# A change to a kernel

A Trainium2 kernel in raw Bass. Each change is traced through the code before it is run; then its result is given, and at the end why.

## The inputs

From the reference program:

~~~python
D_MODEL = 1024
BATCH = 1
SEQ = 256
DEPTH = 2
N_BRANCH = 4
A_HEADS = 4
A_HEAD_DIM = 128
A_WIDTH = A_HEADS * A_HEAD_DIM
IDX_HEADS = 4
IDX_DIM = 64
TOPK_MAX = 256
CB_WIDTH = 512
CB_CONV = 31
CC_WIDTH = 512
CC_CONV = 3
SB_HEADS = 4
SB_HEAD_DIM = 128
SB_WIDTH = SB_HEADS * SB_HEAD_DIM
D_FF = 2816
FFN_CONV = 3
ROPE_THETA = 500000.0
ROT_FRACTION_DIV = 4
BLOCK_Q = 128
NORM_EPS = 1e-6
SPLIT_SIZES = (A_WIDTH, A_WIDTH, A_WIDTH, IDX_HEADS * IDX_DIM, IDX_DIM, IDX_HEADS,
               2 * CB_WIDTH, 3 * CC_WIDTH, 3 * SB_WIDTH, N_BRANCH * D_MODEL)
N_IN = sum(SPLIT_SIZES)
N_A_LAYERS = (DEPTH + 1) // 2
N_B_LAYERS = DEPTH - N_A_LAYERS
HEAD_DIM = 64
N_HEADS = D_MODEL // HEAD_DIM
N_KV = 4
GQA_R = N_HEADS // N_KV
KV_DIM = N_KV * HEAD_DIM
NUM_BUCKETS = 32
MAX_DISTANCE = 2048
CMP_BLOCK = 32
CMP_STRIDE = 16
CMP_HIDDEN = 256
SEL_BLOCK = 64
SEL_TOPN = 8
SEL_Q_CHUNK = 16
FORCE_BONUS = 100.0
WIN = 256
BAND_BLOCK = 128
N_DIL = len(DILATIONS)
RMS_EPS = 1e-6
def setup_inputs(seed=0):
    out = dict(first_inputs(seed))
    for name, value in second_inputs(seed + 1).items():
        if name != "x":
            out[name + "_2"] = value
    return out
def setup_inputs(seed=0):
    import zlib
    import numpy as np
    out = dict(_drawn_inputs(seed))
    spreads = {}
    factors = {'g_qa': 6.286,
     'g_ka': 5.846,
     'cb_ln_b': 4.884,
     'norm_mix_2': 4.397,
     'a_b_gate_2': 5.842,
     'a_pe_k_2': 8.0,
     'a_pe_v_2': 3.044,
     'kv_norm_2': 6.677}
    for name, (base, spread) in spreads.items():
        noise = np.random.default_rng([zlib.crc32(name.encode()), seed]).standard_normal(out[name].shape)
        drawn = base * np.exp(spread * noise) if base else spread * noise
        out[name] = __import__('jax').numpy.asarray(drawn.astype(out[name].dtype))
    for name, factor in factors.items():
        out[name] = (out[name] * factor).astype(out[name].dtype)
    return out
~~~

## The kernel

This version passes the check below. Parts that the changes do not touch are left out, as marked.

~~~python
import math
from contextlib import ExitStack
import numpy as np
import concourse.bass as bass
from concourse import mybir
F32 = mybir.dt.float32
F32R = mybir.dt.float32r
I32 = mybir.dt.int32
ALU = mybir.AluOpType
ACT = mybir.ActivationFunctionType
AX = mybir.AxisListType
P = 128
D = 1024
S = 256
TT = S // P
KT = D // P
DEPTH = 2
HEADS = 4
WIDTH = 512
IDX_DIM = 64
TOPK = S // 4
LONG = 31
SHORT = 3
FF = 2816
FT = FF // P
EPS = 1e-6
# ... lines 27 to 30 left out
QH = 16
DH = 64
CMP_BLOCK = 32
# ... lines 34 to 39 left out
BUCKETS = 32
MAX_DISTANCE = 2048
SPAN = 384
W_Q, W_IDX, W_GLU, W_CC, W_SQ, W_SV, W_GATE = 0, 1536, 1860, 2884, 4420, 5444, 5956
IDX_COLS = 324
CB_GATE, CB_VALUE = W_GLU + WIDTH, W_GLU
CC_OUT, CC_GATE, CC_VALUE = W_CC, W_CC + WIDTH, W_CC + 2 * WIDTH
A_Q, A_KC, A_VC, A_KS, A_VS, A_KW, A_VW, A_GL = 0, 1024, 1280, 1536, 1792, 2048, 2304, 2560
UNIT = 2048
RAW_SLOTS, HIGH_SLOTS, LOW_SLOTS = 3, 4, 3
C_ID, C_ONE, C_MEAN, C_TRI, C_SNEG, C_SKEEP, C_CAUS, C_FREQ, C_CMP = (0, 128, 256, 384, 512, 640, 768, 896, 920)
C_QUAD = C_CMP + TT * CMP_N
C_COLS = C_QUAD + PER_GROUP
# ... lines 53 to 60 left out
PARAM_TILES = 3 * DEPTH + 1
def t5_bucket(dist):
    d = np.maximum(dist, 0)
    half = BUCKETS // 2
# ... lines 65 to 80 left out
    for at, half in ((0, 16), (16, 8)):
# ... lines 82 to 99 left out
def spread(ap, dim, n):
    dims = [list(x) for x in ap.ap]
    return bass.AP(ap.tensor, ap.offset, dims[:dim] + [[0, n]] + dims[dim:])
# ... lines 103 to 105 left out
    rows = np.zeros((PARAM_TILES * P, P), np.float32)
# ... lines 107 to 111 left out
        for at, name in ((M_GATE, "b_gate"), (M_MIX, "g_mix"), (M_FFN, "g_ffn"), (M_CB, "cb_conv_b"),
                         (M_LNG, "cb_ln_g"), (M_LNB, "cb_ln_b"), (M_CC, "cc_conv_w")):
            put(R_MISC(l) + at, a[name][l])
        put(R_FFC(l), a["ffn_conv_w"][l])
    for at, name in ((M2_MIX, "norm_mix_2"), (M2_FFN, "norm_ffn_2"), (M2_KV, "kv_norm_2"), (M2_PEK, "a_pe_k_2"),
                     (M2_PEV, "a_pe_v_2")):
# ... lines 118 to 130 left out
class Signal:
    def __init__(self, sem):
        self.sem, self.base = sem, 0
    def at(self, k):
        assert self.base + k > 0
        return self.base + k
    def close(self, n):
        self.base += n
class Stream:
    def __init__(self):
        self.units = []
# ... lines 142 to 147 stand in the diff
    return [(w[:, first + i * S:min(first + (i + 1) * S, last)], engines[i % len(engines)]) for i in range(n)]
def row_units(w, tiles, engines):
    return [(w[2 * i * P:2 * (i + 1) * P, :], engines[i % len(engines)]) for i in range(tiles // 2)]
def weight_units(a):
    u = []
    for l in range(DEPTH):
# ... lines 154 to 160 stand in the diff
            for third in (CC_GATE, CC_VALUE):
                u += column_units(w, third + i * S, third + (i + 1) * S, "PPPV"[2 * i + (third == CC_VALUE)])
# ... lines 163 to 166 left out
        def outs(name):
            return [(a[name][l][:, h * 512:(h + 1) * 512], "V") for h in range(2)]
        u += gates(2, "VVPP") + gates(1, "PVVV") + outs("w_oc")
# ... lines 170 to 176 stand in the diff
            w = a["a_w_in_2"][0]
# ... lines 178 to 197 stand in the diff
    ctx = ExitStack()
    with ctx:
        place = {}
        def sb(name, shape, dt=F32):
            place[name] = -(-nc.sbuf_base // 32) * 32
            return ctx.enter_context(nc.sbuf_tensor(name, shape, dt))
        def signal(name):
            return Signal(ctx.enter_context(nc.semaphore(name)))
# ... lines 206 to 212 left out
        cst = sb("cst", [P, C_COLS])
# ... lines 214 to 218 left out
        stat = sb("stat", [P, 160])
        WORK = 26624
# ... lines 221 to 227 stand in the diff
        def over(name, base, start, shape, dt=F32R):
            return nc.alloc_sbuf_tensor_at(name, [P] + shape, dt, offset=base + 4 * start)
        first_tiles = over("hT_first", at_h, 0, [2, 1, S])
        other_tiles = over("hT", at_h, 2 * S + LEAD_ROWS, [2, KT - 1, S])
        hT = [[(other_tiles[:, i, k - 1, :] if k else first_tiles[:, i, 0, :]) for k in range(KT)] for i in range(2)]
        def row_tile(v, k):
            return v[k] if isinstance(v, list) else v[:, k, :]
# ... lines 235 to 240 left out
        ident = cst[:, C_ID:C_ID + P]
# ... lines 242 to 250 left out
        def bank(b, n=1):
            return psum[:, b:b + n, :].rearrange("p a b -> p (a b)")
        stage_done = signal("stage_done")
        raw_landed = [ctx.enter_context(nc.semaphore(f"raw_landed{i}")) for i in range(RAW_SLOTS)]
        high_made = ctx.enter_context(nc.semaphore("high_made"))
        low_made = {"P": ctx.enter_context(nc.semaphore("low_made_pool")),
                    "V": ctx.enter_context(nc.semaphore("low_made_vector"))}
        unit_used = signal("unit_used")
        bank_full = signal("bank_full")
        bank_free = signal("bank_free")
# ... lines 261 to 266 stand in the diff
        rows_scaled = signal("rows_scaled")
# ... lines 268 to 300 left out
# ... lines 301 to 308 stand in the diff
        whole_split = signal("whole_split")
        ident_load = signal("ident_load")
# ... lines 311 to 344 left out
        stream = Stream()
        stream.units = [(n, kt, cols, e) for n, (kt, cols, e) in enumerate(unit_shapes)]
# ... lines 347 to 364 left out
        def v_link(ins):
            v_wait(v_done(ins))
# ... lines 367 to 375 left out
        def make_high(act, upto):
            while stream.high < min(upto, len(stream.units)):
                n = stream.high
                act.wait_ge(raw_landed[n % RAW_SLOTS], 16 * (n // RAW_SLOTS + 1))
                if n >= HIGH_SLOTS:
                    act.wait_ge(*stream.freed[n - HIGH_SLOTS])
                act.activation(part(whi, n, HIGH_SLOTS), part(raw, n, RAW_SLOTS), ACT.Copy).then_inc(high_made, 1)
                stream.high += 1
        def make_low(eng, n):
            eng.wait_ge(high_made, n + 1)
            if n >= LOW_SLOTS:
                eng.wait_ge(*stream.freed[n - LOW_SLOTS])
            eng.tensor_tensor(part(wlo, n, LOW_SLOTS), part(raw, n, RAW_SLOTS),
                              part(whi, n, HIGH_SLOTS).bitcast(F32), ALU.subtract).then_inc(stream.low[n][0], 1)
        vector_next = [0]
        def make_lows(dve, upto):
            for n in range(vector_next[0], upto):
                if stream.units[n][3] == "V":
                    make_low(dve, n)
# ... lines 395 to 400 stand in the diff
            stream.freed.append((event.sem, event.at(k)))
# ... lines 402 to 409 left out
# ... lines 410 to 422 stand in the diff
# ... lines 423 to 446 left out
        def inverse_root(dve, y, v, t, src, n_over, k):
            dve.tensor_scalar(v, src, n_over, EPS, ALU.mult, ALU.add).then_inc(variance_ready.sem, 1)
            dve.wait_ge(root_ready.sem, root_ready.at(k))
            v_link(dve.reciprocal(y, t))
            v_link(dve.tensor_tensor(t, v, y, ALU.mult))
            v_link(dve.tensor_tensor(t, t, y, ALU.mult))
            v_link(dve.tensor_scalar(t, t, -0.5, 1.5, ALU.mult, ALU.add))
            v_link(dve.tensor_tensor(y, y, t, ALU.mult))
        def square_root(act, v, t, k):
            act.wait_ge(variance_ready.sem, variance_ready.at(k))
            act.activation(t, v, ACT.Sqrt).then_inc(root_ready.sem, 1)
        def close_roots(n):
            variance_ready.close(n)
            root_ready.close(n)
# ... lines 461 to 464 left out
        root = stat[:, 4:4 + TT]
# ... lines 466 to 480 left out
        def sum_squares(dve):
            total = region(0, 512)
# ... lines 483 to 511 stand in the diff
                                  spread(root_row[:, :], 1, 2), ALU.mult).then_inc(whole_ready.sem, 1)
        def whole_high(act, dst, base, gain, b, turn=0):
# ... lines 514 to 519 left out
            ins.then_inc(whole_taken.sem, 1)
        def whole_low(dve, dst, base, gain, b, turn=0):
            dve.wait_ge(whole_taken.sem, whole_taken.at(4 * turn + b + 1))
            for j in range(2):
                ins = dve.scalar_tensor_tensor(row_tile(dst[1], 2 * b + j), bank(base + b)[:, j * S:(j + 1) * S],
                                               gain(2 * b + j), row_tile(dst[0], 2 * b + j).bitcast(F32),
                                               ALU.mult, ALU.subtract)
            ins.then_inc(whole_split.sem, 1)
        def whole_turned(pe, turn=0):
            pe.wait_ge(whole_split.sem, whole_split.at(4 * turn + 4))
        def close_turn(turns=1):
            rows_high.close(4)
            rows_low.close(1)
# ... lines 533 to 540 stand in the diff
            whole_split.close(4 * turns)
        def first_unit(pe, w, src, tiles, by_columns):
            wd = w[0].shape[2]
            for b in range(4):
                pe.wait_ge(rows_high.sem, rows_high.at(b + 1))
                for j, dst in enumerate(tiles):
                    for k in (2 * b, 2 * b + 1):
                        first = b == j == 0 and k == 0
                        if by_columns:
                            nc.tensor.matmul(dst, w[0][:, k, j * P:(j + 1) * P], src[0][:, k, :], start=first, stop=False)
                            nc.tensor.matmul(dst, w[1][:, k, j * P:(j + 1) * P], src[0][:, k, :], start=False, stop=False)
                        else:
                            nc.tensor.matmul(dst, src[0][:, k, j * P:(j + 1) * P], w[0][:, k, 0:wd], start=first, stop=False)
                            nc.tensor.matmul(dst, src[0][:, k, j * P:(j + 1) * P], w[1][:, k, 0:wd], start=False, stop=False)
            pe.wait_ge(rows_low.sem, rows_low.at(1))
            for j, dst in enumerate(tiles):
                for k in range(KT):
                    if by_columns:
                        mm = nc.tensor.matmul(dst, w[0][:, k, j * P:(j + 1) * P], src[1][:, k, :], start=False, stop=(j, k) == (len(tiles) - 1, KT - 1))
                    else:
                        mm = nc.tensor.matmul(dst, src[1][:, k, j * P:(j + 1) * P], w[0][:, k, 0:wd], start=False,
                                              stop=(j, k) == (len(tiles) - 1, KT - 1))
            return mm
# ... lines 564 to 568 left out
        def setup_stage(base, kind, gain):
# ... lines 570 to 578 left out
            def _(act):
                act.dma_start(cst[:, 0:2 * P], consts[:, 0:2 * P]).then_inc(ident_load.sem, 16)
                act.dma_start(first_gain[:, :], params[:, R_MISC(0) + M_MIX:R_MISC(0) + M_MIX + KT]) \
                   .then_inc(gain_load.sem, 16)
                for dst, src in soon:
                    load(act, dst, src)
                make_high(act, 1)
                act.wait_ge(gain_load.sem, gain_load.at(16))
                for b in range(4):
                    act.wait_ge(x_load[b].sem, x_load[b].at(16))
                    high_pair(act, raw_T[kind], gain, b)
                for b in range(4):
                    square_pair(act, b)
                make_high(act, 2)
                end(act)
            @block.tensor
            def _(pe):
                pe.wait_ge(ident_load.sem, ident_load.at(16))
                end(pe)
            @block.vector
            def _(dve):
                make_lows(dve, 1)
                for b in range(4):
                    low_pair(dve, raw_T[kind], gain, b)
                sum_squares(dve)
                make_lows(dve, 2)
                end(dve)
            close_stage()
            return base
        def load_distances(act):
            act.dma_start(onehot[0:BUCKETS + 1, :], onehots).then_inc(distance_load.sem, 16)
            act.wait_ge(bias_cleared.sem, bias_cleared.at(1))
            act.dma_start(work[0:BUCKETS, 24800:24800 + QH], a["rel_bias_2"]).then_inc(distance_load.sem, 16)
# ... lines 612 to 624 left out
        def add_columns_product(operand, nk, base, kind, gain):
# ... lines 626 to 660 left out
            def _(dve):
                begin(dve)
                make_lows(dve, n0 + count + 2)
                def add(b):
                    dve.wait_ge(unit_used.sem, unit_used.at(count + b))
                    dve.tensor_tensor(pair_of(x, b), pair_of(x, b), bank(base + b), ALU.add).then_inc(rows_added.sem, 1)
                add(0)
                for b in range(4):
                    if b < 3:
# ... lines 670 to 676 stand in the diff
# ... lines 677 to 679 left out
        def add_rows_product(lhsT, nk, base):
            n0, count = len(stream.freed), nk // 2
# ... lines 682 to 725 left out
        def ffn_up_stage(conv, turned, gain, tables=False, final=False):
# ... lines 727 to 733 left out
            RAW, up = 4, turned ^ 4
            def first_bank(n):
                return up + n % 4
            def tiles(n):
                return bank(first_bank(n)).rearrange("p (j s) -> p j s", j=2)
# ... lines 739 to 757 stand in the diff
# ... lines 758 to 772 left out
            def _(act):
# ... lines 774 to 784 left out
# ... lines 785 to 793 stand in the diff
# ... lines 794 to 811 left out
            def _(dve):
# ... lines 813 to 853 left out
                if tables:
                    dve.memset(work[0:BUCKETS + 1, 24800:24800 + QH], NEG).then_inc(bias_cleared.sem, 1)
# ... lines 856 to 877 stand in the diff
                low(pairs - 1)
# ... lines 879 to 894 left out
# ... lines 895 to 901 stand in the diff
        glu = region(0, 4, S + LONG - 1)
        qk = region(2048, TT, 1024)
        sig = [region(4096 + i * 512, 2, S) for i in range(2)]
        YT = [[over(f"branch{b}_{i}", at_work, 4096 + 2048 * b + 1024 * i, [4, S]) for i in range(2)] for b in range(3)]
# ... lines 906 to 928 left out
        score = region(24976, TT, S)
# ... lines 930 to 943 left out
        def mixer_stage(l, turned, norm_gain):
            n0, count, rows, RAW = len(stream.freed), 48, raw_T["mixer"], 4
            INDEX = (RAW, RAW + 1)
# ... lines 947 to 960 left out
            def _(pe):
# ... lines 962 to 965 left out
                def dense(n):
# ... lines 967 to 1004 left out
                    if n == 0:
                        first_unit(pe, w, rows, [b[:, j * S:(j + 1) * S] for j in range(2)], True).then_inc(bank_full.sem, 1)
                        release_unit(bank_full, 1)
# ... lines 1008 to 1015 stand in the diff
                                                  [row_tile(v, k) for v in (rows if n < RAW else hT)], k == 0, k == KT - 1)
# ... lines 1017 to 1123 left out
                end(pe)
# ... lines 1125 to 1133 stand in the diff
                    src = bank(p % 2).rearrange("p (a s) -> p a s", a=2)
# ... lines 1135 to 1184 left out
                for n in range(count):
# ... lines 1186 to 1250 left out
                    if n == 8:
                        conv_out(0)
                    if n == 11:
                        conv_out(1).then_inc(norm_input.sem, 1)
                        square_root(act, stat[:, 84:102], stat[:, 102:120], 2)
                    if n == 16:
                        act.wait_ge(centered.sem, centered.at(1))
                        act.activation(squared_u, conv_b, ACT.Square).then_inc(norm_input.sem, 1)
                    if n == 18:
                        square_root(act, score[:, 0, :], score[:, 1, :], 3)
                        for g in range(4):
                            copy_heads(g)
                    if n == 19:
                        act.wait_ge(cc_done.sem, cc_done.at(1))
# ... lines 1265 to 1322 left out
            def _(dve):
                begin(dve)
                def lows(n):
                    make_lows(dve, n0 + n)
# ... lines 1327 to 1340 left out
                def long_conv(i, k0, k1):
                    for k in range(k0, k1):
                        for ct in (2 * i, 2 * i + 1):
                            acc = bank(2 + i)[:, (ct % 2) * S:(ct % 2 + 1) * S]
                            tap = par[:, R_LONG(l) + 4 * k + ct:R_LONG(l) + 4 * k + ct + 1]
                            if k == 0:
                                cb = R_MISC(l) + M_CB + ct
                                ins = dve.tensor_scalar(acc, glu[:, ct, 0:S], tap, par[:, cb:cb + 1], ALU.mult, ALU.add)
                            else:
                                v_wait(last[ct])
                                ins = dve.scalar_tensor_tensor(acc, glu[:, ct, k:k + S], tap, acc, ALU.mult, ALU.add)
                            last[ct] = v_done(ins)
# ... lines 1353 to 1367 left out
                def add_branch(n):
                    first = n if n in branch_of else n - 1
                    i, which = branch_of[first], (32, 38, 44, 46).index(first)
                    for j in range(2):
# ... lines 1372 to 1384 left out
                        else:
                            dve.tensor_tensor(g, g, bank(p % 2), ALU.mult).then_inc(dense_free[p % 2].sem, 1)
                            dve.wait_ge(dense_free[p % 2].sem, dense_free[p % 2].at(p // 2 + 1))
                            dve.tensor_tensor(m, m, g, ALU.add).then_inc(branch_added.sem, 1)
# ... lines 1389 to 1398 stand in the diff
                    dve.wait_ge(side_load.sem, side_load.at(side_loads[0]))
# ... lines 1400 to 1408 stand in the diff
# ... lines 1409 to 1415 left out
                ki = idx[:, :, 256:320]
                dve.wait_ge(squares_ready.sem, squares_ready.at(1))
                v_link(dve.tensor_scalar(squares[:, :, 8:9], squares[:, :, 8:9], float(P) / IDX_DIM, None, ALU.mult))
                inverse_root(dve, stat[:, 120:138], stat[:, 84:102], stat[:, 102:120], stat[:, 48:66], 1.0 / P, 2)
                lows(16)
                v_link(dve.tensor_tensor(heads, heads, spread(roots[:, :, 0:8], 3, P), ALU.mult))
                for e in range(2):
                    view = heads[:, :, 4 * e:4 * e + 4, :]
                    gain = spread(spread(g_head[:, l, e, :], 1, HEADS), 1, TT)
# ... lines 1425 to 1451 left out
                dve.tensor_tensor(cc_acc, cc_acc, gb, ALU.mult).then_inc(cc_done.sem, 1)
                dve.wait_ge(means_ready.sem, means_ready.at(2))
                rstd = picked[:, 0, :]
                inverse_root(dve, rstd, score[:, 0, :], score[:, 1, :], bank(3)[:, 0:S], 1.0, 3)
                lows(22)
                dve.tensor_tensor(conv_b, conv_b, spread(rstd, 1, 4), ALU.mult).then_inc(centered.sem, 1)
                branch_low(2, cc_acc)
# ... lines 1459 to 1573 left out
            for event, total in ((norm_input, 2), (means_ready, 2), (rows_rotated, 1), (heads_turned, 6), (heads_copied, 6),
# ... lines 1575 to 1580 left out
                event.close(total)
# ... lines 1582 to 1588 stand in the diff
# ... lines 1589 to 1598 left out
        def compressed_attention_layer(turned_at, gain):
# ... lines 1600 to 1649 left out
            def _(pe):
# ... lines 1651 to 1657 left out
                def dense_half(n, j):
# ... lines 1659 to 1689 left out
                    if n == 0:
                        if j:
                            tiles = [b[:, e * S:e * S + wd] for e in range(TT)]
                            first_unit(pe, w, rows, tiles, False).then_inc(bank_full.sem, 1)
# ... lines 1694 to 1701 stand in the diff
                        if n < RAW:
# ... lines 1703 to 1838 left out
# ... lines 1839 to 1847 stand in the diff
                        src = bass.AP(table_dram.tensor, P - 1 - r, [[SPAN, ROWS], [HEAD_SKEW, QH], [1, S]])
# ... lines 1849 to 1851 left out
                def evict(n):
# ... lines 1853 to 1862 left out
                    elif n in BLOCK_UNITS:
                        act.activation(kcmp[0:DH, BLOCK_UNITS[n], 0:GROUPS:2, :], halves, ACT.Copy)
                        ins = act.activation(kcmp[DH:P, BLOCK_UNITS[n], 0:GROUPS:2, 0:S - 1], halves[:, :, 1:S], ACT.Copy)
                    else:
                        for t in range(TT):
                            ins = act.activation(vv[:, n - 1, t], b[:, t * S:(t + 1) * S], ACT.Copy, scale=root[:, t:t + 1])
                    ins.then_inc(dense_free[p % 2].sem, 1)
# ... lines 1870 to 1979 left out
            def _(dve):
                begin(dve)
                def lows(n):
                    make_lows(dve, n0 + n)
# ... lines 1984 to 2044 left out
                def block_weights(t):
# ... lines 2046 to 2052 left out
                    v_link(dve.tensor_scalar(mx, mx, 1e-30, None, ALU.max))
# ... lines 2054 to 2064 stand in the diff
                                                   ALU.mult, ALU.add)
# ... lines 2066 to 2071 stand in the diff
                odd_copy(3, kd[:, 0], 0)
# ... lines 2073 to 2165 left out
            for event, total in ((unit_used, 2), (operand_ready, 2), (inner_ready, 2), (inner_taken, 2), (hidden_ready, 4),
                                 (hidden_copied, 2), (blocks_ready, 2), (keys_copied, 4), (blocks_probs, TT),
                                 (block_maxima, TT), (block_exped, TT), (side_free, 1), (context_ready, 2), (group_ready, 2), (group_taken, 2), (group_summed, 2),
# ... lines 2169 to 2175 stand in the diff
        d_k = region(0, ND, GROUPS, S).rearrange("p a g s -> p a g s")
# ... lines 2177 to 2181 left out
        def dilated_attention_layer(turned, gain_kv, gain_q):
# ... lines 2183 to 2220 left out
            def _(pe):
                unit = [None]
                def dense_half(n, j):
# ... lines 2224 to 2235 left out
                    if n == 0:
                        if j:
                            first_unit(pe, w, rows, [b[:, t * S:(t + 1) * S] for t in range(TT)], False).then_inc(bank_full.sem, 1)
# ... lines 2239 to 2246 stand in the diff
                                              [v[:, k, :] for v in w], k == 0, k == KT - 1)
# ... lines 2248 to 2314 left out
            def _(act):
# ... lines 2316 to 2322 left out
                def evict(n):
                    act.wait_ge(bank_full.sem, bank_full.at(n + 1))
                    b = own(n)
                    if n >= KV:
                        q = n - KV
                        dst = d_q[q // ND % 2][:, q % ND].rearrange("p a s -> p (a s)")
                        ins = act.activation(dst, b, ACT.Copy, scale=DH ** -0.5)
                    elif n < ND:
                        for t in range(TT):
                            ins = act.activation(d_v[:, n, t], b[:, t * S:(t + 1) * S], ACT.Copy, scale=root[:, t:t + 1])
                    else:
# ... lines 2334 to 2351 left out
                def high(j):
                    if j == KT - 1:
                        act.wait_ge(context_ready.sem, context_ready.at(KT))
# ... lines 2355 to 2363 stand in the diff
                            whole_high(act, hT, turned, gain_kv, b)
# ... lines 2365 to 2394 left out
            def _(dve):
# ... lines 2396 to 2421 left out
                def weigh(s):
                    _, _, _, blocks = step(s)
                    for e in range(2):
                        dve.wait_ge(exps_ready.sem, exps_ready.at(2 * s + e + 1))
                        v_link(dve.reciprocal(rec(s, e), den(s, e)))
# ... lines 2427 to 2433 stand in the diff
                    whole_low(dve, hT, turned, gain_kv, b)
# ... lines 2435 to 2457 left out
# ... lines 2458 to 2464 stand in the diff
            for event in (probs_turned, turned_copied):
# ... lines 2466 to 2495 left out
        def weight_stream():
# ... lines 2497 to 2513 left out
# ... lines 2514 to 2519 stand in the diff
        turned = setup_stage(4, "mixer", lambda k: first_gain[:, k:k + 1])
# ... lines 2521 to 2564 left out
~~~

## The check

Each version is built for the chip and then run in the instruction-level simulator with its race detector on. The run must end, and the outputs must be finite and agree with the reference within bounds. A version can fail by a data race, a semaphore race, a deadlock, NaN or inf, wrong values, a read of memory that it has not written, or a refusal by the build. The simulator fills memory that was never written with NaN and refuses most reads of bytes that still belong to an earlier tile.

## Change 1, to the kernel above

~~~diff
--- before.py
+++ after.py
@@ -142,6 +142,7 @@
         self.low = []
         self.freed = []
         self.high = 0
+        self.after = {}
         self.made = {"P": 0, "V": 0}
 def column_units(w, first, last, engines):
     n = -(-(last - first) // S)
@@ -154,7 +155,7 @@
         w = a["w_in"][l]
         for i in range(2):
             for half in (CB_GATE, CB_VALUE):
-                u += column_units(w, half + i * S, half + (i + 1) * S, "V")
+                u += column_units(w, half + i * S, half + (i + 1) * S, "VP"[i == 1 and half == CB_GATE])
         u += [(w[i * 512:(i + 1) * 512, W_IDX:W_GLU], "P") for i in range(2)]
         u += column_units(w, W_Q, W_IDX, "P")
         for i in range(2):
@@ -170,7 +171,7 @@
         u += gates(0, "V") + outs("w_ob") + gates(3, "V") + outs("w_oa") + outs("w_od")
         u += row_units(a["w_merge"][l], KT, "V")
         for c in range(FT // 2):
-            u += [(a["w_ffn_gate"][l][:, c * S:(c + 1) * S], "V"), (a["w_ffn_up"][l][:, c * S:(c + 1) * S], "V")]
+            u += [(a["w_ffn_gate"][l][:, c * S:(c + 1) * S], "VP"[c == 1]), (a["w_ffn_up"][l][:, c * S:(c + 1) * S], "V")]
         u += row_units(a["w_ffn_down"][l], FT, "V")
     for l in range(2):
         if l == 0:
@@ -178,20 +179,20 @@
             def hidden(name):
                 return [(a[name][0][i * 1024:(i + 1) * 1024, :], "V") for i in range(2)]
             for first in (A_GL, A_VS, A_VW, A_KS, A_KW, A_Q, A_KC, A_VC, A_Q + S, A_Q + 2 * S):
-                u += column_units(w, first, min(first + S, A_GL + 3 * QH), "V")
+                u += column_units(w, first, min(first + S, A_GL + 3 * QH), "VP"[first == A_VW])
             u += hidden("a_w1_k_2") + hidden("a_w1_v_2") + column_units(w, A_Q + 3 * S, A_Q + 4 * S, "V")
             u += row_units(a["a_w_out_2"][0], KT, "V")
         else:
             for part in (S, 0):
                 for n in range(len(DILATIONS)):
-                    u += column_units(a["kv_w_2"], 2 * S * n + part, 2 * S * n + part + S, "V")
+                    u += column_units(a["kv_w_2"], 2 * S * n + part, 2 * S * n + part + S, "VP"[part == S and n == 2])
             for c in range(0, D, S):
                 for n in range(len(DILATIONS)):
                     u += column_units(a["b_w_q_2"][0], n * D + c, n * D + c + S, "V")
             u += row_units(a["b_w_out_2"][0], KT, "V")
         w = a["ffn_w_up_2"][l]
         for c in range(FT // 2):
-            u += [(w[:, c * S:(c + 1) * S], "V"), (w[:, FF + c * S:FF + (c + 1) * S], "V")]
+            u += [(w[:, c * S:(c + 1) * S], "VP"[c == 1]), (w[:, FF + c * S:FF + (c + 1) * S], "V")]
         u += row_units(a["ffn_w_down_2"][l], FT, "V")
     return u
 def two_part_transformer(nc, a, unit_shapes, weights, params, consts, onehots, out):
@@ -221,7 +222,7 @@
         work = sb("work", [P, WORK])
         posi = sb("posi", [P, TT], I32)
         root_row = sb("root_row", [P, S])
-        root_diag = sb("root_diag", [P, TT, P])
+        square_sum = sb("square_sum", [P, S])
         first_gain = sb("first_gain", [P, KT])
         psum = ctx.enter_context(nc.psum_tensor("psum", [P, 8, 512], F32))
         at_h, at_work = place["h_place"], place["work"]
@@ -261,6 +262,8 @@
         vector_step = signal("vector_step")
         scalar_step = signal("scalar_step")
         variance_ready = signal("variance_ready")
+        row_variance = signal("row_variance")
+        row_deviation = signal("row_deviation")
         root_ready = signal("root_ready")
         parts_ready = signal("parts_ready")
         rows_added = signal("rows_added")
@@ -301,8 +304,6 @@
         rows_squared = signal("rows_squared")
         squares_summed = signal("squares_summed")
         columns_summed = signal("columns_summed")
-        root_made = signal("root_made")
-        root_turned = signal("root_turned")
         root_spread = signal("root_spread")
         whole_ready = signal("whole_ready")
         whole_taken = signal("whole_taken")
@@ -395,6 +396,8 @@
             vector_next[0] = max(vector_next[0], upto)
         def take_unit(pe, n):
             pe.wait_ge(*stream.low[n])
+            return unit_parts(n)
+        def unit_parts(n):
             _, kt, _, _ = stream.units[n]
             return [part(b, n, k).rearrange("p (k c) -> p k c", k=kt) for b, k in ((whi, HIGH_SLOTS), (wlo, LOW_SLOTS))]
         def release_unit(event, k):
@@ -410,13 +413,26 @@
         def await_pair(pe):
             if handed_over:
                 pe.wait_ge(*handed_over.pop(0))
-        def columns_product(pe, b, w, src, root_base=None):
+        def columns_product(pe, b, w, src):
             for j in range(2):
-                if j and root_base is not None:
-                    spread_root(pe, root_base)
                 for k in range(KT):
                     mm = three_passes(b[:, j * S:(j + 1) * S], [v[:, k, j * P:(j + 1) * P] for v in w],
                                       [row_tile(v, k) for v in src], k == 0, k == KT - 1)
+            return mm
+        def whole_product(pe, n, b, src):
+            halves = [(b[:, j * S:(j + 1) * S], k, j) for j in range(2) for k in range(KT)]
+            pe.wait_ge(high_made, n + 1)
+            w = unit_parts(n)
+            pe.wait_ge(whole_taken.sem, whole_taken.at(4))
+            for i, (dst, k, j) in enumerate(halves):
+                nc.tensor.matmul(dst, w[0][:, k, j * P:(j + 1) * P], row_tile(src[0], k), start=i == 0, stop=False)
+            whole_turned(pe)
+            for dst, k, j in halves:
+                nc.tensor.matmul(dst, w[0][:, k, j * P:(j + 1) * P], row_tile(src[1], k), start=False, stop=False)
+            pe.wait_ge(*stream.low[n])
+            for i, (dst, k, j) in enumerate(halves):
+                mm = nc.tensor.matmul(dst, w[1][:, k, j * P:(j + 1) * P], row_tile(src[0], k), start=False,
+                                      stop=i == len(halves) - 1)
             return mm
         def rotary_angles(dve):
             tmp = region(10200, 2 * TT, 24)
@@ -483,29 +499,29 @@
             for b in range(1, 4):
                 dve.wait_ge(rows_squared.sem, rows_squared.at(b + 1))
                 v_link(dve.tensor_tensor(total, total, region(512 * b, 512), ALU.add))
-            dve.tensor_tensor(root_diag.rearrange("p t s -> p (t s)"), total[:, 0:S], total[:, S:2 * S], ALU.add) \
-               .then_inc(squares_summed.sem, 1)
+            dve.tensor_tensor(square_sum[:, :], total[:, 0:S], total[:, S:2 * S], ALU.add).then_inc(squares_summed.sem, 1)
         def sum_columns(pe, base):
+            stream.after[len(stream.freed) + 1] = (squares_summed.sem, squares_summed.at(1))
             pe.wait_ge(squares_summed.sem, squares_summed.at(1))
-            for t in range(TT):
-                mm = nc.tensor.matmul(bank((base ^ 4) + 3)[:, t:t + 1], root_diag[:, t, :], cst[:, C_ONE:C_ONE + 1],
-                                      start=True, stop=True)
-            mm.then_inc(columns_summed.sem, 1)
+            nc.tensor.matmul(bank((base ^ 4) + 3)[:, 0:S], cst[:, C_ONE:C_ONE + P], square_sum[:, :], start=True, stop=True) \
+              .then_inc(columns_summed.sem, 1)
+        def root_halves(base):
+            return bank((base ^ 4) + 3)[:, 0:S], bank((base ^ 4) + 3)[:, S:2 * S]
         def roots_of_rows(dve, base):
+            v, t = root_halves(base)
+            y = root_row[:, :]
             dve.wait_ge(columns_summed.sem, columns_summed.at(1))
-            inverse_root(dve, root, stat[:, 6:6 + TT], stat[:, 8:8 + TT], bank((base ^ 4) + 3)[:, 0:TT], 1.0 / D, 1)
-            for t in range(TT):
-                ins = dve.tensor_scalar(root_diag[:, t, :], ident, root[:, t:t + 1], None, ALU.mult)
-            ins.then_inc(root_made.sem, 1)
-        def root_of_variance(act):
-            square_root(act, stat[:, 6:6 + TT], stat[:, 8:8 + TT], 1)
-        def spread_root(pe, base):
-            pe.wait_ge(root_made.sem, root_made.at(1))
-            nc.tensor.matmul(bank((base ^ 4) + 3)[:, 0:S], cst[:, C_ONE:C_ONE + P],
-                             root_diag.rearrange("p t s -> p (t s)"), start=True, stop=True).then_inc(root_turned.sem, 1)
-        def copy_root(act, base):
-            act.wait_ge(root_turned.sem, root_turned.at(1))
-            act.activation(root_row[:, :], bank((base ^ 4) + 3)[:, 0:S], ACT.Copy).then_inc(root_spread.sem, 1)
+            dve.tensor_scalar(v, v, 1.0 / D, EPS, ALU.mult, ALU.add).then_inc(row_variance.sem, 1)
+            dve.wait_ge(row_deviation.sem, row_deviation.at(1))
+            v_link(dve.reciprocal(y, t))
+            v_link(dve.tensor_tensor(t, v, y, ALU.mult))
+            v_link(dve.scalar_tensor_tensor(t, t, -0.5, y, ALU.mult, ALU.mult))
+            dve.scalar_tensor_tensor(y, t, 1.5, y, ALU.add, ALU.mult).then_inc(root_spread.sem, 1)
+            dve.wait_ge(root_spread.sem, root_spread.at(1))
+        def root_of_variance(act, base):
+            v, t = root_halves(base)
+            act.wait_ge(row_variance.sem, row_variance.at(1))
+            act.activation(t, v, ACT.Sqrt).then_inc(row_deviation.sem, 1)
         def whole_rows(dve, base):
             for b in range(4):
                 dve.tensor_tensor(bank(base + b).rearrange("p (j s) -> p j s", j=2), x[:, 2 * b:2 * b + 2, :],
@@ -533,8 +549,8 @@
             rows_squared.close(4)
             squares_summed.close(1)
             columns_summed.close(1)
-            root_made.close(1)
-            root_turned.close(1)
+            row_variance.close(1)
+            row_deviation.close(1)
             root_spread.close(1)
             whole_ready.close(4)
             whole_taken.close(4 * turns)
@@ -670,7 +686,6 @@
                         add(b + 1)
                     low_pair(dve, raw_T[kind], gain, b)
                 sum_squares(dve)
-                make_lows(dve, n0 + count + 3)
                 end(dve)
             unit_used.close(count + 3)
             rows_added.close(4)
@@ -739,19 +754,18 @@
             def await_banks(pe, n):
                 if n == 3:
                     pe.wait_ge(root_spread.sem, root_spread.at(1))
-                if n == RAW:
-                    whole_turned(pe)
                 if n >= RAW:
                     pe.wait_ge(bank_free.sem, bank_free.at(n - 3))
             @block.tensor
             def _(pe):
                 for n in range(2 * pairs):
-                    w = take_unit(pe, n0 + n)
                     await_banks(pe, n)
-                    if n == 0:
-                        mm = first_unit(pe, w, rows, [bank(up)[:, j * S:(j + 1) * S] for j in range(2)], True)
+                    if n == RAW:
+                        mm = whole_product(pe, n0 + n, bank(first_bank(n)), hT)
+                    elif n == 0:
+                        mm = first_unit(pe, take_unit(pe, n0 + n), rows, [bank(up)[:, j * S:(j + 1) * S] for j in range(2)], True)
                     else:
-                        mm = columns_product(pe, bank(first_bank(n)), w, rows if n < RAW else hT, turned if n == 1 else None)
+                        mm = columns_product(pe, bank(first_bank(n)), take_unit(pe, n0 + n), rows if n < RAW else hT)
                     mm.then_inc(bank_full.sem, 1)
                     release_unit(bank_full, n + 1)
                     if n == 0:
@@ -785,9 +799,8 @@
                 def high(c):
                     act.wait_ge(context_ready.sem, context_ready.at(c + 1))
                     act.activation(fT[0][:, 2 * c:2 * c + 2, :], prod[:, c % 2], ACT.Copy).then_inc(context_read.sem, 1)
+                root_of_variance(act, turned)
                 make_high(act, n0 + 4)
-                root_of_variance(act)
-                copy_root(act, turned)
                 for b in range(4):
                     whole_high(act, hT, turned, gain, b)
                 for c in range(pairs):
@@ -856,22 +869,20 @@
                 if conv is not None:
                     v_link(dve.memset(gpad.rearrange("p b j s -> p (b j) s")[:, :, 0:pad], 0.0))
                 roots_of_rows(dve, turned)
-                dve.wait_ge(root_spread.sem, root_spread.at(1))
                 for c in range(pairs):
                     gate(c)
                     if c == 0:
                         whole_rows(dve, turned)
+                        make_lows(dve, n0 + 4)
                     if conv is not None:
                         short_conv(c)
                     if c == 0:
-                        make_lows(dve, n0 + 4)
+                        for b in range(4):
+                            whole_low(dve, hT, turned, gain, b)
                     else:
                         low(c - 1)
                         make_lows(dve, n0 + 2 * c + 4)
                     product(c)
-                    if c == 0:
-                        for b in range(4):
-                            whole_low(dve, hT, turned, gain, b)
                     make_lows(dve, n0 + 2 * c + 5)
                     if tables and 4 <= c < 8:
                         copy_distance(dve, turned, c - 4)
@@ -895,7 +906,6 @@
             if final:
                 rows_turned.close(4)
                 rows_back.close(4)
-            close_roots(1)
             close_turn()
             close_stage()
         G = [region(i * 2048, 8, S) for i in range(2)]
@@ -1008,8 +1018,6 @@
                         sum_columns(pe, turned)
                         return
                     for j in range(2):
-                        if n == j == 1:
-                            spread_root(pe, turned)
                         for k in range(KT):
                             if columns(n):
                                 mm = three_passes(b[:, j * S:(j + 1) * S], [v[:, k, j * P:(j + 1) * P] for v in w],
@@ -1125,9 +1133,8 @@
             @block.scalar
             def _(act):
                 begin(act)
+                root_of_variance(act, turned)
                 make_high(act, n0 + 4)
-                root_of_variance(act)
-                copy_root(act, turned)
                 def evict(n, *views, func=ACT.Copy, bias=None, more=True):
                     p = product_of[n]
                     act.wait_ge(bank_full.sem, bank_full.at(p + 1))
@@ -1389,10 +1396,8 @@
                 dve.memset(glu[:, :, 0:LONG - 1], 0.0)
                 dve.memset(vpad[:, :, 0:SHORT - 1], 0.0)
                 roots_of_rows(dve, turned)
-                dve.wait_ge(root_spread.sem, root_spread.at(1))
                 glu_gate(0)
                 whole_rows(dve, turned)
-                lows(3)
                 lows(4)
                 glu_product(0)
                 if l == 0:
@@ -1400,9 +1405,9 @@
                 for b in range(4):
                     whole_low(dve, hT, turned, norm_gain, b)
                 glu_gate(1)
-                long_conv(0, 0, 4)
+                long_conv(0, 0, 3)
                 glu_product(1)
-                long_conv(0, 4, LONG)
+                long_conv(0, 3, LONG)
                 v_wait(last[1])
                 nc.vector.nop().then_inc(conv_done.sem, 1)
                 if l == 0:
@@ -1582,7 +1587,7 @@
             for i, total in enumerate((2, 1, 1, HEADS)):
                 branch_taken[i].close(total)
                 branch_ready[i].close(1)
-            close_roots(3)
+            close_roots(2)
             gate_scaled.close(2)
             unit_used.close(1)
             if l == 0:
@@ -1694,8 +1699,6 @@
                             release_unit(bank_full, 1)
                             sum_columns(pe, turned_at)
                         return
-                    if n == j == 1:
-                        spread_root(pe, turned_at)
                     if n == RAW and j == 0:
                         whole_turned(pe)
                     for k in range(KT):
@@ -1839,9 +1842,8 @@
             @block.scalar
             def _(act):
                 begin(act)
+                root_of_variance(act, turned_at)
                 make_high(act, n0 + HIGH_SLOTS)
-                root_of_variance(act)
-                copy_root(act, turned_at)
                 def load_tables():
                     act.wait_ge(side_store.sem, side_store.at(0))
                     for r in range(0, P, ROWS):
@@ -2054,11 +2056,10 @@
                     v_link(dve.reciprocal(mx, mx))
                     v_link(dve.tensor_tensor(mx, mx, gl[:, t, 0:3 * QH:3], ALU.mult))
                     dve.tensor_tensor(pr, pr, spread(mx, 2, n), ALU.mult).then_inc(blocks_probs.sem, 1)
-                for i in range(2):
-                    ins = dve.memset(blk[i], 0.0)
-                v_link(ins)
                 roots_of_rows(dve, turned_at)
-                dve.wait_ge(root_spread.sem, root_spread.at(1))
+                spare = root_halves(turned_at)[0].rearrange("p (t s) -> p t s", t=TT)
+                v_link(dve.tensor_tensor(spare, root_row.rearrange("p (t s) -> p t s", t=TT), spread(ident, 1, TT), ALU.mult))
+                v_link(dve.tensor_reduce(root, spare, AX.X, ALU.add))
                 dve.wait_ge(bank_full.sem, bank_full.at(1))
                 for t in range(TT):
                     ins = dve.scalar_tensor_tensor(gl[:, t], own(0)[:, t * S:t * S + 3 * QH], root[:, t:t + 1], b_gl[:, :],
@@ -2066,6 +2067,9 @@
                 ins.then_inc(dense_free[0].sem, 1)
                 whole_rows(dve, turned_at)
                 lows(4)
+                for i in range(2):
+                    ins = dve.memset(blk[i], 0.0)
+                v_link(ins)
                 for b in range(4):
                     whole_low(dve, hT, turned_at, gain, b)
                 lows(6)
@@ -2169,7 +2173,6 @@
                                  (context_read, GROUPS), (table_load, 16 * (P // ROWS + 2))):
                 event.close(total)
             hand_over(4)
-            close_roots(1)
             close_turn()
             close_stage()
         ND = len(DILATIONS)
@@ -2239,8 +2242,6 @@
                             release_unit(bank_full, 1)
                             sum_columns(pe, turned)
                         return
-                    if n == j == 1:
-                        spread_root(pe, turned)
                     for k in range(KT):
                         if n < ND:
                             mm = three_passes(b[:, j * S:(j + 1) * S], [v[:, k, j * P:(j + 1) * P] for v in rows],
@@ -2355,9 +2356,8 @@
                     else:
                         act.wait_ge(context_taken.sem, context_taken.at(j + 1))
                     act.activation(joined[0][:, j, :], context_of(j), ACT.Copy).then_inc(context_read.sem, 1)
+                root_of_variance(act, turned)
                 make_high(act, n0 + HIGH_SLOTS)
-                root_of_variance(act)
-                copy_root(act, turned)
                 for n in range(LEAD):
                     if n == 1:
                         for b in range(4):
@@ -2427,7 +2427,6 @@
                         pr = probs[:, 2 * (s % 2) + e, 0:blocks * P]
                         dve.tensor_scalar(pr, pr, rec(s, e), None, ALU.mult).then_inc(probs_ready.sem, 1)
                 roots_of_rows(dve, turned)
-                dve.wait_ge(root_spread.sem, root_spread.at(1))
                 whole_rows(dve, turned)
                 make_lows(dve, n0 + 4)
                 for b in range(4):
@@ -2458,7 +2457,6 @@
             bank_full.close(count)
             bank_free.close(count)
             operand_ready.close(ND)
-            close_roots(1)
             close_turn(2)
             for event in (scores_ready, maxima_ready, exps_ready, probs_ready):
                 event.close(2 * STEPS)
@@ -2514,6 +2512,8 @@
             def _(pool):
                 for n, unit in enumerate(stream.units):
                     if unit[3] == "P":
+                        if n in stream.after:
+                            pool.wait_ge(*stream.after[n])
                         make_low(pool, n)
         def col(base):
             return lambda k: par[:, base + k:base + k + 1]
~~~

### Trace

1. Hunks in order.
   - `Stream.after` is a new dict.
   - Unit letters: the third unit of each stage shown becomes "P".
   - `root_diag` becomes `square_sum` [P, 256], the same bytes.
   - `row_variance` and `row_deviation` are added; `root_made` and `root_turned` go.
   - `take_unit` is split into itself and `unit_parts`. `columns_product` loses `spread_root`, and `whole_product` is new.
   - The row root moves into PSUM bank (base^4)+3, both halves, and `root_row`.
   - `close_turn` closes the new signals.
   - One `make_lows` goes from `add_columns_product`.
   - The FFN stage is re-ordered on PE, ACT and DVE, and loses `close_roots(1)`.
   - Mixer: `root_of_variance(act, turned)` moves to the head, `lows(3)` goes, tap splits change from 4 to 3, `close_roots(3)` becomes `close_roots(2)`.
   - Compressed layer: `root` is rebuilt by a diagonal reduce, memsets move, `close_roots(1)` goes.
   - Dilated layer: the same removals, without the rebuild.
   - Pool waits on `stream.after`.

2. Unit letters against `stream.after`. `sum_columns` runs after the release of unit 0 of a stage, so `len(stream.freed) + 1` is n0+2. Mixer units go GATE i=0 (n0), VALUE i=0 (n0+1), GATE i=1 (n0+2): letter "P". In the FFN, c == 1 gate is n0+2. In the compressed layer A_GL, A_VS, A_VW puts A_VW at n0+2. In the dilated layer part S, n == 2 is n0+2. All four match. For the first mixer, Pool waits for `squares_summed`, incremented by the setup stage's DVE; `make_high(act, n0 + 4)` supplies `high_made` >= 3. Low slot 2 is new (n < LOW_SLOTS). No cycle through Pool there.

3. New root arithmetic. PE: `bank((base ^ 4) + 3)[:, 0:S]` = ones.T @ `square_sum`, 128 partitions by 256 columns, 1 KiB, inside one bank. `cst[:, C_ONE:C_ONE + P]` is columns 128..255, covered by the `ident_load` of `consts[:, 0:2 * P]`, which PE awaits in setup. DVE then forms v = sum/1024 + 1e-6 in place, ACT writes t = sqrt(v), DVE takes y = 1/t, t = v*y, t = -0.5*t*y, y = (t + 1.5)*y. This is the same Newton step as `inverse_root`. Every DVE instruction takes at most one tensor from PSUM (`t` with `y`, `v` with `y`), which is what the Trainium skill's PSUM page demands. All PSUM writes are 4-byte.

4. Order of that handshake in the first mixer. DVE increments `row_variance`; ACT waits at(1), increments `row_deviation`; DVE waits at(1). ACT does this before `make_high(act, n0 + 4)`. Does PE need that high before `columns_summed`? PE needs only unit 0, whose high and low came in setup (`make_high(act, 1)`, `make_lows(dve, 1)`). So `columns_summed` fires and the three engines proceed. The DVE chain has a `v_link` between dependent steps, and the last write is awaited through `root_spread`.

5. Who else counted on `variance_ready` and `root_ready`? In the old code `root_of_variance` was `square_root(act, ..., 1)` and `roots_of_rows` was `inverse_root(..., 1)`; each gave one increment. In the mixer the printed remaining users are:
   - DVE `inverse_root(dve, stat[:, 120:138], stat[:, 84:102], stat[:, 102:120], stat[:, 48:66], 1.0 / P, 2)`
   - ACT at n == 11 `square_root(act, stat[:, 84:102], stat[:, 102:120], 2)`
   - DVE `inverse_root(dve, rstd, score[:, 0, :], score[:, 1, :], bank(3)[:, 0:S], 1.0, 3)`
   - ACT at n == 18 `square_root(act, score[:, 0, :], score[:, 1, :], 3)`

   None is in a hunk. Old total: 1 + 1 + 1 = 3, agreeing with `close_roots(3)`. New total: 2, agreeing with `close_roots(2)`. The indices should run 1 and 2 but remain 2 and 3.

6. Running it with numbers in the first mixer. Both signals have base 0: the setup stage calls neither `inverse_root` nor `close_roots` in the printed lines. DVE reaches the heads' `inverse_root`: the `tensor_scalar` increments `variance_ready` from 0 to 1. DVE then does `dve.wait_ge(root_ready.sem, root_ready.at(2))`, needing 2. ACT, at n == 11, does `act.wait_ge(variance_ready.sem, variance_ready.at(2))`, needing 2 and seeing 1. ACT's own `root_ready` increment comes after that wait. The only other `variance_ready` increment is DVE's second `inverse_root`, behind DVE's blocked wait. `root_ready` is 0. Neither engine can move.

7. Could an unseen line supply the missing increment? `close_roots(3)` in the passing version must equal its real increments, and the three accounted for fill it. `row_variance` and `row_deviation` are separate semaphores, so the row root no longer counts toward either. The wait is therefore unmet on every schedule.

8. Does anything fail before that point? The tap split `long_conv(0, 0, 3)` then `long_conv(0, 3, LONG)` still covers taps 0..30. `lows(4)` subsumes the removed `lows(3)`, unit 2 being Pool's. `whole_rows` reads `root_row` after the `root_spread` wait. The rest of the mixer's use of bank 3 is in left-out lines; `long_conv(1, ...)` and the mean at `bank(3)[:, 0:S]` come from DVE or later in its order. No earlier fault follows from the printed lines.

9. Remaining places. FFN: PE at n == 3 waits `root_spread` before writing bank up+3, where v and t live; the last read of t is the instruction that increments it, so this closes. `whole_product` awaits `high_made`, `whole_taken`, `whole_split` and the unit's low before the operands each one guards.
   The compressed layer writes `root` from the diagonal: `spare` overlays v, whose last reader precedes it, and identity times `root_row` summed over a row gives the root of that partition's token.
   The dilated layer: `act.activation(d_v[:, n, t], ..., scale=root[:, t:t + 1])` still reads `root`, yet `roots_of_rows` no longer writes it and no hunk rebuilds it there. The printed lines leave the compressed layer's value, hence a wrong scale. That would be wrong values, but much later.

10. Weighing. The certain and earliest fault is the mixer handshake of step 6: DVE holds at `root_ready` >= 2 and ACT at `variance_ready` >= 2 while the counts are 0 and 1. The stale `root` in the dilated layer stands behind it and would not be reached. The forecast is a deadlock in the first mixer stage.

Verdict before the run: it deadlocks (chance of passing: 3 in 100).

### Result

The version deadlocked.

~~~text
DeadlockException: Deadlock detected!
simulate(): machine quiescent with 47 timeline(s) still parked — deadlock:
  core 0 I-21250: parked on SemWait { wait: SyncWait { sync_type: semaphore, id: 106, ant_name: Some("low_made_vector"), wait_mode: sem_ge_imm, wait_value: Some(4), wait_reg: None }, receive_overhead_ns: 0 }
  core 0 I-21806: parked on SemWait { wait: SyncWait { sync_type: semaphore, id: 104, ant_name: Some("high_made"), wait_mode: sem_ge_imm, wait_value: Some(27), wait_reg: None }, receive_overhead_ns: 8 }
  core 0 I-2736: parked on SemWait { wait: SyncWait { sync_type: semaphore, id: 112, ant_name: Some("variance_ready"), wait_mode: sem_ge_imm, wait_value: Some(2), wait_reg: None }, receive_overhead_ns: 8 }
  core 0 I-3353: parked on SemWait { wait: SyncWait { sync_type: semaphore, id: 115, ant_name: Some("root_ready"), wait_mode: sem_ge_imm, wait_value: Some(2), wait_reg: None }, receive_overhead_ns: 7 }
[cut]
~~~

## Trying a fix

Step 6 found it: the last two printed lines park ACT at `variance_ready` >= 2 and DVE at `root_ready` >= 2, both from the first mixer's stale indices 2 and 3. The message is cut after them. Step 9's stale `root` is mended too, with an ACT wait.

~~~diff
--- before.py
+++ after.py
@@ -265,4 +265,5 @@
         row_variance = signal("row_variance")
         row_deviation = signal("row_deviation")
+        root_kept = signal("root_kept")
         root_ready = signal("root_ready")
         parts_ready = signal("parts_ready")
@@ -519,4 +520,9 @@
             dve.scalar_tensor_tensor(y, t, 1.5, y, ALU.add, ALU.mult).then_inc(root_spread.sem, 1)
             dve.wait_ge(root_spread.sem, root_spread.at(1))
+        def keep_root(dve):
+            spare = square_sum.rearrange("p (t s) -> p t s", t=TT)
+            v_link(dve.tensor_tensor(spare, root_row.rearrange("p (t s) -> p t s", t=TT), spread(ident, 1, TT), ALU.mult))
+            v_link(dve.tensor_reduce(root, spare, AX.X, ALU.add))
+            nc.vector.nop().then_inc(root_kept.sem, 1)
         def root_of_variance(act, base):
             v, t = root_halves(base)
@@ -1260,10 +1266,10 @@
                     if n == 11:
                         conv_out(1).then_inc(norm_input.sem, 1)
-                        square_root(act, stat[:, 84:102], stat[:, 102:120], 2)
+                        square_root(act, stat[:, 84:102], stat[:, 102:120], 1)
                     if n == 16:
                         act.wait_ge(centered.sem, centered.at(1))
                         act.activation(squared_u, conv_b, ACT.Square).then_inc(norm_input.sem, 1)
                     if n == 18:
-                        square_root(act, score[:, 0, :], score[:, 1, :], 3)
+                        square_root(act, score[:, 0, :], score[:, 1, :], 2)
                         for g in range(4):
                             copy_heads(g)
@@ -1422,5 +1428,5 @@
                 dve.wait_ge(squares_ready.sem, squares_ready.at(1))
                 v_link(dve.tensor_scalar(squares[:, :, 8:9], squares[:, :, 8:9], float(P) / IDX_DIM, None, ALU.mult))
-                inverse_root(dve, stat[:, 120:138], stat[:, 84:102], stat[:, 102:120], stat[:, 48:66], 1.0 / P, 2)
+                inverse_root(dve, stat[:, 120:138], stat[:, 84:102], stat[:, 102:120], stat[:, 48:66], 1.0 / P, 1)
                 lows(16)
                 v_link(dve.tensor_tensor(heads, heads, spread(roots[:, :, 0:8], 3, P), ALU.mult))
@@ -1458,5 +1464,5 @@
                 dve.wait_ge(means_ready.sem, means_ready.at(2))
                 rstd = picked[:, 0, :]
-                inverse_root(dve, rstd, score[:, 0, :], score[:, 1, :], bank(3)[:, 0:S], 1.0, 3)
+                inverse_root(dve, rstd, score[:, 0, :], score[:, 1, :], bank(3)[:, 0:S], 1.0, 2)
                 lows(22)
                 dve.tensor_tensor(conv_b, conv_b, spread(rstd, 1, 4), ALU.mult).then_inc(centered.sem, 1)
@@ -1845,4 +1851,5 @@
                 root_of_variance(act, turned_at)
                 make_high(act, n0 + HIGH_SLOTS)
+                act.wait_ge(root_kept.sem, root_kept.at(1))
                 def load_tables():
                     act.wait_ge(side_store.sem, side_store.at(0))
@@ -2058,7 +2065,5 @@
                     dve.tensor_tensor(pr, pr, spread(mx, 2, n), ALU.mult).then_inc(blocks_probs.sem, 1)
                 roots_of_rows(dve, turned_at)
-                spare = root_halves(turned_at)[0].rearrange("p (t s) -> p t s", t=TT)
-                v_link(dve.tensor_tensor(spare, root_row.rearrange("p (t s) -> p t s", t=TT), spread(ident, 1, TT), ALU.mult))
-                v_link(dve.tensor_reduce(root, spare, AX.X, ALU.add))
+                keep_root(dve)
                 dve.wait_ge(bank_full.sem, bank_full.at(1))
                 for t in range(TT):
@@ -2175,4 +2180,5 @@
             hand_over(4)
             close_turn()
+            root_kept.close(1)
             close_stage()
         ND = len(DILATIONS)
@@ -2359,4 +2365,5 @@
                 root_of_variance(act, turned)
                 make_high(act, n0 + HIGH_SLOTS)
+                act.wait_ge(root_kept.sem, root_kept.at(1))
                 for n in range(LEAD):
                     if n == 1:
@@ -2428,4 +2435,5 @@
                         dve.tensor_scalar(pr, pr, rec(s, e), None, ALU.mult).then_inc(probs_ready.sem, 1)
                 roots_of_rows(dve, turned)
+                keep_root(dve)
                 whole_rows(dve, turned)
                 make_lows(dve, n0 + 4)
@@ -2459,4 +2467,5 @@
             operand_ready.close(ND)
             close_turn(2)
+            root_kept.close(1)
             for event in (scores_ready, maxima_ready, exps_ready, probs_ready):
                 event.close(2 * STEPS)
~~~

The indices 1 and 2 match the mixer's two increments and `close_roots(2)`. `keep_root` rebuilds `root` in both attention layers; its scratch `square_sum` is free once `columns_summed` is awaited, and ACT waits for `root_kept` before it reads `root`. That adds one semaphore, closed once per layer. The main risk is a further race or deadlock in left-out lines of the stages that the run never reached. Chance of passing: 70 in 100.

The patched version passed the check.

The run confirms that the renumbered waits cure the deadlock and that the added code passes; the patched version was not run on a chip. "both from the first mixer's stale indices 2 and 3" is too wide: both printed waits come from the index 2 calls. No run shows that `keep_root`, the move to `square_sum` or either ACT wait was needed.

## Why change 1 failed

The deciding rule comes from the code: a wait cannot ask for more increments than can come before it. In the kernel before the change, the row root supplied the first increment of `variance_ready` and of `root_ready`, which made the mixer's later indices right. A chip would hang too: the Trainium skill, on debugging hangs, names unsatisfiable semaphore waits as a cause.

The trace in hindsight. The forecast was right. Steps 5 and 6 decided it. Steps 6 and 7 leaned on left-out mixer lines for there being no other increment; step 7 bounded them by `close_roots(3)`, and the pass with the renumbered indices bears that out.

The dilated layer's `scale=root[:, t:t + 1]` of step 9, with no rebuild of `root`, was never reached, so no run shows what it would do alone. The patched version calls `keep_root(dve)` there and lets ACT wait for it. Step 8's doubt about bank 3 in left-out lines is met as far as the patched version passes the check.

To carry over. When one user of a shared counting semaphore moves to a new semaphore, recount the wait index of every remaining user, not just the total at the close. Check also that every value the moved code used to write is still written, and ordered, before each later reader.
